# A change to a kernel

A Trainium2 kernel in raw Bass. Each change is traced through the code before it is run; then its result is given, and at the end why.

## The inputs

From the reference program:

~~~python
D_MODEL = 1024
BATCH = 1
SEQ = 256
DEPTH = 1
EPS = 1e-5
ROPE_THETA = 10000.0
GLA_HEADS = 4
GLA_DK = 64
GLA_DV = 128
GLA_GATE_RANK = 16
GLA_GATE_TEMP = 16.0
GLA_CHUNK = 64
GLA_QK = GLA_HEADS * GLA_DK
GLA_V = GLA_HEADS * GLA_DV
DIL_PAIRS = ((128, 1), (512, 4), (2048, 16))
DIL_GROUPS = 3
DIL_HEADS = 4
DIL_HEAD_DIM = 128
DIL_BLOCK = 128
DIL_W = DIL_GROUPS * DIL_HEADS * DIL_HEAD_DIM
DIL_OUT = DIL_HEADS * DIL_HEAD_DIM
N_BRANCHES = 2
MEM_LEN = 256
XATTN_HEADS = 4
XATTN_HEAD_DIM = 128
N_EXPERTS = 32
TOP_K = 4
D_FF = D_MODEL
SWIGLU_ALPHA = 1.702
SWIGLU_LIMIT = 7.0
MOE_BLOCK = 256
IN_SIZES = (GLA_QK, GLA_QK, GLA_V, GLA_V, GLA_GATE_RANK, DIL_W, DIL_W, DIL_W)
D_IN = 2 * GLA_QK + 2 * GLA_V + GLA_GATE_RANK + 3 * DIL_W
kernel_name = "hybrid_gla_dilated_moe_block"
~~~

The reference program's inputs, by name, type and shape:

~~~text
x: float32 [1, 256, 1024]
mem: float32 [1, 256, 1024]
positions: int32 [1, 256]
norm1_g: float32 [1, 1024]
w_in: float32 [1, 1024, 6160]
w_gla_a2: float32 [1, 16, 256]
b_gla_a2: float32 [1, 256]
gla_norm_g: float32 [1, 512]
w_branch_gla: float32 [1, 512, 1024]
w_branch_dil: float32 [1, 512, 1024]
w_branch_gate: float32 [1, 1024, 2048]
b_branch_gate: float32 [1, 2048]
w_mix_out: float32 [1, 1024, 1024]
norm2_g: float32 [1, 1024]
mem_norm_g: float32 [1, 1024]
w_xq: float32 [1, 1024, 512]
w_xkv: float32 [1, 1024, 1024]
w_xo: float32 [1, 512, 1024]
norm3_g: float32 [1, 1024]
w_router: float32 [1, 1024, 32]
b_router: float32 [1, 32]
w_gate: float32 [1, 32, 1024, 1024]
b_gate: float32 [1, 32, 1024]
w_up: float32 [1, 32, 1024, 1024]
b_up: float32 [1, 32, 1024]
w_down: float32 [1, 32, 1024, 1024]
b_down: float32 [1, 32, 1024]
final_norm_g: float32 [1024]
~~~

## The kernel

This version passes the check below. Parts that the changes do not touch are left out, as marked.

~~~python
from contextlib import ExitStack
import numpy as np
import concourse.bass as bass
from concourse import mybir
F32 = mybir.dt.float32
F16 = mybir.dt.float16
I32 = mybir.dt.int32
U32 = mybir.dt.uint32
ALU = mybir.AluOpType
ACT = mybir.ActivationFunctionType
AX = mybir.AxisListType.X
P = 128
T = 256
TT = T // P
D = 1024
C = D // P
M = 256
EPS = 1e-5
# ... lines 19 to 25 left out
E = 32
TOPK = 4
SLOTS = 64
EG = 4
GROUPS = E // EG
ROUNDS = T // SLOTS
LIMIT = 7.0
ALPHA = 1.702
# ... lines 34 to 42 left out
BANKS = 8
# ... lines 44 to 49 left out
FILLS = ["vec"] + [f"x_T{i}" for i in range(4)] + ["q_g", "k_g", "alr", "v_g0", "v_g1", "r_g0", "r_g1", "lg"]
# ... lines 51 to 55 left out
for _h in range(NH):
# ... lines 57 to 59 left out
    else:
        FILLS += [f"pt{_h - 1}{g}" for g in range(NG)]
    if _h == 2:
        FILLS += ["pv0"]
FILLS += ["xk0"] + [f"pt3{g}" for g in range(NG)] + ["pv1"]
for _i in range(2):
    FILLS += [f"bg{2 * _i}", f"bg{2 * _i + 1}", f"bd{2 * _i}", f"bd{2 * _i + 1}"]
# ... lines 67 to 73 stand in the diff
                  "xo0": "xo01", "xo1": "xo11"})
_N = FILLS.index("f_T0")
BANK = {f: i % BANKS if i < _N else (i - _N) % 4 for i, f in enumerate(FILLS)}
TURN = {f: sum(BANK[e] == BANK[f] for e in FILLS[:i]) for i, f in enumerate(FILLS)}
USES = [sum(BANK[f] == b for f in FILLS) for b in range(BANKS)]
def _program(nc, A, out):
    ctx = ExitStack()
    with ctx:
        def sb(name, shape, dt=F32):
            return ctx.enter_context(nc.sbuf_tensor(name, shape, dt))
        def sem(name):
            return ctx.enter_context(nc.semaphore(name))
# ... lines 86 to 88 left out
        reg_m = sb("reg_m", [P, C * T])
        reg_t = sb("reg_t", [P, C * T])
# ... lines 91 to 93 left out
        ident = sb("ident", [P, P])
        tri16 = sb("tri16", [P, P])
        tri_s = sb("tri_s", [P, P])
        ones = sb("ones", [P, P])
        masks = sb("masks", [P, 6, P])
        vT = sb("vT", [P, 44])
        iota_s = sb("iota_s", [P, SLOTS])
        iota_e = sb("iota_e", [P, E])
# ... lines 102 to 108 stand in the diff
        neg_half = sb("neg_half", [P, 4])
        over = sb("over", [P, 1], I32)
        place, gate, mask = route[:, 0], route[:, 1], route[:, 2]
        def region(r, at, *shape):
            n = int(np.prod(shape))
            v = r[:, at:at + n]
            if len(shape) == 1:
                return v
            names = "abcdef"[:len(shape)]
            return v.rearrange(f"p ({' '.join(names)}) -> p {' '.join(names)}",
                               **{k: s for k, s in zip(names[1:], shape[1:])})
# ... lines 120 to 124 left out
        brows = region(ring, at + 6144, 2, D)
        kS = region(ring, at + 9216, 2, TT, NSUB, P)
        S = region(ring, at + 11264, 2, 9 * P)
# ... lines 128 to 138 left out
        def parts(r, at, chunks):
            return r[:, at:at + chunks * T].bitcast(F16).rearrange("p (k c t) -> p k c t", k=2, c=chunks)
        def paired(u):
            return cut[u % EARLY].rearrange("p k (i c n) -> p k i c n", i=2, c=C)
        def rotary_cut(u, part, i):
            src = raw[u % EARLY].rearrange("p (c i n) -> p c i n", c=2 * C, i=2)
            dst = cut[u % EARLY].rearrange("p k (i c n) -> p k i c n", i=2, c=2 * C)
# ... lines 146 to 159 stand in the diff
        alr = region(reg_g, 2048, T)
        w2 = region(reg_g, 2304, T)
        w_alr = region(reg_g, 2560, C, 16)
        w_alr16 = reg_g[:, 3968:4096].bitcast(F16).rearrange("p (k c n) -> p k c n", k=2, c=C)
# ... lines 164 to 178 left out
        gateT = region(reg_o, 1024, T)
# ... lines 180 to 199 left out
        g4 = region(reg_l, 2096, TT, TOPK)
        logit = region(reg_l, 2112, TT, E)
        totals = region(reg_l, 2176, E)
        pt = [ctx.enter_context(nc.psum_tensor(f"bank{b}", [P, 512], F32)) for b in range(BANKS)]
        ld_x = [sem(f"ld_x{t}") for t in range(TT)]
        ld_mem, ld_rows, ld_small, ld_alr, ld_route, ld_late, ld_brows, consts = (sem(n) for n in
            ("ld_mem", "ld_rows", "ld_small", "ld_alr", "ld_route", "ld_late", "ld_brows", "consts"))
        half_ld = [sem(f"half_ld{s}") for s in range(EARLY)]
        w_high, w_low = sem("w_high"), sem("w_low")
        f_high, f_low = sem("f_high"), sem("f_low")
        x_high = sem("x_high")
        alr_cut = sem("alr_cut")
        late_ld = [sem(f"late_ld{s}") for s in range(NSLOT)]
        gu_used, dn_used = sem("gu_used"), sem("dn_used")
        full = [sem(f"full{b}") for b in range(BANKS)]
        free = [sem(f"free{b}") for b in range(BANKS)]
        dve_chain, act_chain, pool_chain = sem("dve_chain"), sem("act_chain"), sem("pool_chain")
        norm_ss, norm_xn = sem("norm_ss"), sem("norm_xn")
        trig_in, trig_out = sem("trig_in"), sem("trig_out")
        mod_ready, masks_ready = sem("mod_ready"), sem("masks_ready")
        th_r, ln_ready, anchors, gla_exp, gla_qk, go_ss = (sem(n) for n in
            ("th_r", "ln_ready", "anchors", "gla_exp", "gla_qk", "go_ss"))
        s_ready, s_exp, s_prob, merged_sum, merged_ready = (sem(n) for n in
            ("s_ready", "s_exp", "s_prob", "merged_sum", "merged_ready"))
        xs_max, xs_exp, xs_prob = sem("xs_max"), sem("xs_exp"), sem("xs_prob")
        top_ready, top_exp, gate_ready, over_ready = (sem(n) for n in
            ("top_ready", "top_exp", "gate_ready", "over_ready"))
        sel_ready, selG_ready, gathered, xg_act, xg_dve, selT_full, selT_act, selT_dve = (sem(n) for n in
            ("sel_ready", "selG_ready", "gathered", "xg_act", "xg_dve", "selT_full", "selT_act", "selT_dve"))
# ... lines 229 to 234 stand in the diff
        def take(eng, name):
            eng.wait_ge(full[BANK[name]], TURN[name] + 1)
            return pt[BANK[name]]
        def emptied(eng, name):
            eng.wait_ge(free[BANK[name]], TURN[name] + 1)
        def chain(eng, s):
            count = [0]
            def link(ins):
                count[0] += 1
                ins.then_inc(s, 1)
                eng.wait_ge(s, count[0])
            return link
        def bc(ap, n):
            return ap.unsqueeze(2).to_broadcast([ap.shape[0], ap.shape[1], n])
        def mid(ap, n):
            return ap.unsqueeze(1).to_broadcast([ap.shape[0], n, ap.shape[1]])
# ... lines 251 to 271 left out
        for q in range(8):
            SRC[f"eg{q}"] = w_gate_br[:, :, q * 256:(q + 1) * 256]
        def slot_of(v):
# ... lines 275 to 282 stand in the diff
            more = eng.value_load(over[0:1, 0:1], min_val=0, max_val=1)
            with eng.If(more > 0):
                with eng.Fori(1, ROUNDS) as r:
# ... lines 286 to 299 stand in the diff
                m, q = ORDER[v % UPE]
                s = slot_of(v)
                src = mats[m][bass.ds(e, 1), :, q * UNIT:(q + 1) * UNIT]
# ... lines 303 to 310 left out
            first = [0]
# ... lines 312 to 337 left out
            def body(n, k):
                for v in range(per):
                    slot_left(v, k * EG)
                    load(v, n * EG + v // UPE)
# ... lines 342 to 357 left out
        def _(pool):
            link = chain(pool, pool_chain)
            roots = [0]
            def root(a, b):
                roots[0] += 1
                pool.wait_ge(root_asked, roots[0])
                pool.tensor_tensor(st[:, a:b], st[:, a:b], neg_half[:, 0:b - a], ALU.pow).then_inc(root_done, 1)
            link(pool.memset(ident[:], 0.0))
            pool.affine_select(out=ident[:], in_=ident[:], compare_op=ALU.not_equal, fill=1.0, base=0,
                               pattern=[[-1, P]], channel_multiplier=1).then_inc(consts, 1)
            link(pool.memset(neg_half[:], -0.5))
            pool.dma_start(w2[0:16, :], A["w_gla_a2"][0]).then_inc(ld_small, 16)
            pool.dma_start(w2[16:17, :], A["b_gla_a2"]).then_inc(ld_small, 16)
            pool.dma_start(invf, A["inv_freq"]).then_inc(ld_small, 16)
            pool.dma_start(pos_i, A["positions"].to_broadcast([P, T])).then_inc(ld_small, 16)
# ... lines 373 to 375 left out
            pool.affine_select(out=tri16[:], in_=tri16[:], compare_op=ALU.is_ge, fill=0.0, base=0,
                               pattern=[[1, P]], channel_multiplier=-1).then_inc(consts, 1)
            link(pool.memset(tri_s[:], 1.0))
            pool.affine_select(out=tri_s[:], in_=tri_s[:], compare_op=ALU.is_gt, fill=0.0, base=0,
                               pattern=[[1, P]], channel_multiplier=-1).then_inc(consts, 1)
            pool.memset(ones[:], 1.0).then_inc(consts, 1)
            pool.memset(alr[0:32, :], 1.0).then_inc(consts, 1)
            pool.memset(kS, 0.0).then_inc(consts, 1)
            pool.iota(iota_s[:], pattern=[[1, SLOTS]], base=0, channel_multiplier=0,
                      allow_small_or_imprecise_dtypes=True).then_inc(consts, 1)
            pool.iota(iota_e[:], pattern=[[1, E]], base=0, channel_multiplier=0,
                      allow_small_or_imprecise_dtypes=True).then_inc(consts, 1)
            pool.iota(diff_i, pattern=[[1, P]], base=T, channel_multiplier=-1).then_inc(consts, 1)
# ... lines 389 to 397 stand in the diff
            pool.wait_ge(mod_ready, 1)
            for m in (1, 3, 5):
                pool.affine_select(out=masks[:, m, :], in_=masks[:, m, :], compare_op=ALU.is_ge, fill=NEG,
# ... lines 401 to 406 left out
            pool.dma_start(b_dn[0:E, :], A["b_down"][0]).then_inc(ld_late, 16)
# ... lines 408 to 414 left out
        def _(act):
            link = chain(act, act_chain)
            for name, at_row, n in (("norm1_g", 0, 8), ("mem_norm_g", 8, 8), ("norm2_g", 16, 8),
                                    ("gla_norm_g", 24, 4), ("b_branch_gate", 28, 16)):
                act.dma_start(rows[at_row:at_row + n, :],
                              A[name][0].rearrange("(c p) -> c p", p=P)).then_inc(ld_rows, 16)
            def copy(dst, src):
                return act.activation(dst, src, ACT.Copy)
            def unscaled(dst, src):
                return act.activation(dst, src, ACT.Copy, scale=1 / WS)
            def free_bank(name):
                return free[BANK[name]]
# ... lines 427 to 441 left out
            def high(dst, src, scale):
                act.activation(dst, src, ACT.Copy, scale=scale).then_inc(x_high, 1)
# ... lines 444 to 447 left out
            def squares(norm, src, junk, t, part, n):
                act.activation(junk[:, t, part * n:(part + 1) * n], src[:, t, part * n:(part + 1) * n], ACT.Square,
                               accum_out=ssq[:, norm, t, part:part + 1]).then_inc(norm_ss, 1)
# ... lines 451 to 458 left out
            act.activation(w_alr16[:, 0], w_alr, ACT.Copy, scale=WS).then_inc(alr_cut, 1)
# ... lines 460 to 463 left out
            for name, dst in (("q_g", qg), ("k_g", kg)):
# ... lines 465 to 468 left out
                unscaled(dst.rearrange("p a b -> p (a b)"), b[:]).then_inc(free_bank(name), 1)
            b = take(act, "alr")
            act.wait_ge(consts, 9)
            act.activation(alr[0:16, :], b[0:16, 0:T], ACT.Copy, scale=1 / WS).then_inc(free_bank("alr"), 1)
# ... lines 473 to 476 left out
            for a in range(2):
                cut_ahead(f"v_g{a}")
                b = take(act, f"v_g{a}")
                unscaled(vg[:, :, a * 256:(a + 1) * 256], two_tiles(b)).then_inc(free_bank(f"v_g{a}"), 1)
# ... lines 481 to 493 left out
            copy(B.rearrange("p a b -> p (a b)"), b[:]).then_inc(free_bank("cum"), 1)
# ... lines 495 to 512 left out
            for g in range(NG):
                for a in range(2):
# ... lines 515 to 517 left out
                    unscaled(vd[:, :, o:o + 256], two_tiles(b)).then_inc(free_bank(f"v_d{g}{a}"), 1)
# ... lines 519 to 521 left out
            for t in range(TT):
                b = take(act, f"go{t}")
                for hd in range(GH):
                    act.activation(og[:, t, hd * P:(hd + 1) * P], b[:, hd * P:(hd + 1) * P], ACT.Square,
                                   accum_out=st[:, 8 + t * 4 + hd:9 + t * 4 + hd]).then_inc(go_ss, 1)
            def softmax_exp(hd):
                act.wait_ge(s_ready, hd + 1)
                for t, (c0, c1) in enumerate(((0, 3 * P), (3 * P, 9 * P))):
                    act.activation(S[:, hd % 2, c0:c1], S[:, hd % 2, c0:c1], ACT.Exp, scale=ATT_SCALE,
                                   bias=st[:, 36 + 2 * (hd % 2) + t:37 + 2 * (hd % 2) + t],
                                   accum_out=st[:, 40 + 2 * (hd % 2) + t:41 + 2 * (hd % 2) + t]).then_inc(s_exp, 1)
            def probs_T(hd):
                for g in range(2):
                    b = take(act, f"pt{hd}{g}")
                    copy(PT[:, hd % 2, g, :], b[:, 0:3 * P]).then_inc(free_bank(f"pt{hd}{g}"), 1)
            def branch_gates(q):
# ... lines 538 to 543 left out
                ins.then_inc(free_bank(f"eg{q}"), 1)
# ... lines 545 to 558 left out
            def x_keys(a):
                cut_ahead(f"xk{a}")
                b = take(act, f"xk{a}")
                unscaled(xk[:, 2 * a:2 * a + 2, :].rearrange("p a b -> p (a b)"), b[:])\
                    .then_inc(free_bank(f"xk{a}"), 1)
# ... lines 564 to 580 left out
            unscaled(xv[:, :, 0:256], two_tiles(b)).then_inc(free_bank("xv0"), 1)
# ... lines 582 to 584 left out
            def x_values(t):
                b = take(act, f"xv1{t}")
                unscaled(xv[:, t, 256:512], b[:, 0:256]).then_inc(free_bank(f"xv1{t}"), 1)
            def x_queries(a):
                b = take(act, f"xq{a}")
                unscaled(xq[:, 2 * a:2 * a + 2, :].rearrange("p a b -> p (a b)"), b[:])\
                    .then_inc(free_bank(f"xq{a}"), 1)
# ... lines 592 to 596 left out
            def x_exp(hd):
                act.wait_ge(xs_max, hd + 1)
                b = pt[BANK[f"xs{hd}"]]
                for t in range(TT):
                    act.activation(xP[:, hd, t, :], b[:, t * M:(t + 1) * M], ACT.Exp, scale=ATT_SCALE,
                                   bias=st[:, 44 + 2 * (hd % 2) + t:45 + 2 * (hd % 2) + t],
                                   accum_out=st[:, 48 + 2 * (hd % 2) + t:49 + 2 * (hd % 2) + t])\
                        .then_inc(xs_exp if t == 0 else free_bank(f"xs{hd}"), 1)
            def x_probs_T(hd):
                b = take(act, f"xt{hd}")
                copy(xPT[:, hd].rearrange("p a b -> p (a b)"), b[:]).then_inc(free_bank(f"xt{hd}"), 1)
# ... lines 608 to 614 left out
            x_probs_T(1)
            x_exp(3)
            x_probs_T(2)
# ... lines 618 to 645 stand in the diff
                        c = 2 * q + i
                        ins = act.activation(xg[:, c, :], pt[2][:, i * T:(i + 1) * T], ACT.Copy,
# ... lines 648 to 655 stand in the diff
                    for i in range(2):
                        act.wait_ge(g_ready, k * 2 * EG + (2 * j + i + 1))
                        act.activation(sg_sb[:, 4 * i:4 * i + 4, :], g_sb[:, 4 * i:4 * i + 4, :], ACT.Sigmoid,
                                       scale=ALPHA).then_inc(sg_ready, 1)
                    act.wait_ge(y_full, k * EG + (j + 1))
                    copy(y, pt[2][:]).then_inc(y_ready, 1)
            expert_groups(act, body)
            for t in range(TT):
                for i in range(2):
                    act.wait_ge(acc_full, 2 * t + i + 1)
                    act.activation(out_sb[:, t, i * 512:(i + 1) * 512], pt[4 + 2 * t + i][:], ACT.Square,
                                   accum_out=st[:, 56 + 2 * t + i:57 + 2 * t + i]).then_inc(fin_ss, 1)
        LINKS = 3 * 2 * EG
        def next_round(dve, r):
            dve.wait_ge(round_chain, r)
            dve.tensor_scalar(place, place, -float(SLOTS), None, ALU.add).then_inc(round_chain, 1)
# ... lines 672 to 674 left out
        def _(dve):
            link = chain(dve, dve_chain)
            roots = [0]
            def rsqrt_mean(dst, src, n):
                dve.tensor_scalar(dst, src, 1.0 / n, EPS, ALU.mult, ALU.add).then_inc(root_asked, 1)
                roots[0] += 1
                dve.wait_ge(root_done, roots[0])
            def free_bank(name):
                return free[BANK[name]]
            squared, halves, highs = [0], [0], [0]
# ... lines 685 to 702 left out
            def low_T(prefix, q, dst, gain):
# ... lines 704 to 709 left out
                ins.then_inc(free_bank(f"{prefix}{q}"), 1)
            def normed(norm, nparts, src, dst, at):
                squared[0] += TT * nparts
                dve.wait_ge(norm_ss, squared[0])
                if nparts == 1:
                    rsqrt_mean(st[:, at:at + 2], ssq[:, norm, :, 0], D)
                else:
                    link(dve.reduce_sum(st[:, at:at + 2], ssq[:, norm, :, 0:nparts], AX))
                    rsqrt_mean(st[:, at:at + 2], st[:, at:at + 2], D)
# ... lines 719 to 724 stand in the diff
            dve.tensor_scalar(vT[:, 24:28], b[:, 24:28], 0.5 / WS, None, ALU.mult)
            dve.tensor_scalar(vT[:, 28:44], b[:, 28:44], 0.5, None, ALU.mult).then_inc(free_bank("vec"), 1)
            emptied(dve, "vec")
# ... lines 728 to 751 left out
            dve.wait_ge(consts, 9)
# ... lines 753 to 762 left out
            for a in range(2):
# ... lines 764 to 767 left out
                dve.scalar_tensor_tensor(v, v, 1.0, b[:].rearrange("p (t n) -> p t n", t=TT), ALU.add, ALU.mult)\
                    .then_inc(free_bank(f"r_g{a}"), 1)
            b = take(dve, "lg")
            dve.wait_ge(ln_ready, 1)
            dve.scalar_tensor_tensor(la.rearrange("p a b -> p (a b)"), b[:], 0.0,
                                     lnz.rearrange("p a b -> p (a b)"), ALU.min, ALU.subtract)\
                .then_inc(free_bank("lg"), 1)
            def rotary(name, dst, before):
# ... lines 776 to 783 left out
                dve.tensor_tensor(dst[:, 1, :], rot[:, 0, 1, :], rot[:, 1, 0, :], ALU.add)\
                    .then_inc(free_bank(name), 1)
# ... lines 786 to 793 left out
            dve.tensor_copy(bT[:].rearrange("p a c e -> p (a c e)"), b[:]).then_inc(free_bank("bias"), 1)
# ... lines 795 to 818 left out
            for hd in range(GH):
# ... lines 820 to 823 left out
                dve.tensor_copy(scT[:, hd, 2 * P:3 * P], b[:, 2 * P:3 * P]).then_inc(free_bank(f"gs{hd}"), 1)
# ... lines 825 to 828 left out
            for t in range(TT):
# ... lines 830 to 836 left out
                ins.then_inc(free_bank(f"go{t}"), 1)
            maskf = masks[:].rearrange("p m s -> p (m s)")
            def scores(hd):
# ... lines 840 to 842 left out
                dve.tensor_tensor_reduce(out=S[:, i, 0:3 * P].rearrange("p (g s) -> p g s", g=NG),
                                         in0=b[:, 0:3 * P].rearrange("p (g s) -> p g s", g=NG),
                                         in1=masks[:, 1::2, :], scale=1.0, scalar=-3e38, op0=ALU.add, op1=ALU.max,
                                         accum_out=st[:, 32:33]).then_inc(free_bank(f"s{hd}0"), 1)
                b = take(dve, f"s{hd}1a")
                dve.tensor_tensor_reduce(out=S[:, i, 3 * P:7 * P], in0=b[:], in1=maskf[:, 0:4 * P], scale=1.0,
                                         scalar=-3e38, op0=ALU.add, op1=ALU.max, accum_out=st[:, 33:34])\
                    .then_inc(free_bank(f"s{hd}1a"), 1)
                b = take(dve, f"s{hd}1b")
                dve.tensor_tensor_reduce(out=S[:, i, 7 * P:9 * P], in0=b[:, 0:2 * P], in1=maskf[:, 4 * P:6 * P],
                                         scale=1.0, scalar=-3e38, op0=ALU.add, op1=ALU.max,
                                         accum_out=st[:, 34:35]).then_inc(free_bank(f"s{hd}1b"), 1)
# ... lines 855 to 865 left out
            def probs_T(hd):
                b = take(dve, f"pt{hd}2")
                dve.tensor_copy(PT[:, hd % 2, 2, :], b[:, 0:3 * P]).then_inc(free_bank(f"pt{hd}2"), 1)
            def out_low(name, dst, a):
                b = take(dve, name)
                low(dst[:, 1, 2 * a:2 * a + 2, :].rearrange("p a b -> p (a b)"), b[:], 1.0,
                    dst[:, 0, 2 * a:2 * a + 2, :].rearrange("p a b -> p (a b)")).then_inc(free_bank(name), 1)
# ... lines 873 to 887 left out
            for i in range(2):
                cut_ahead(f"gla{i}")
                for q in (2 * i, 2 * i + 1):
# ... lines 891 to 894 left out
                    dve.scalar_tensor_tensor(g0, g0, 1.0, b[:], ALU.add, ALU.mult).then_inc(free_bank(f"bg{q}"), 1)
                cut_ahead(f"dil{i}")
                for q in (2 * i, 2 * i + 1):
# ... lines 898 to 900 left out
                    dve.scalar_tensor_tensor(g1, g1, 1.0, b[:], ALU.add, ALU.mult).then_inc(free_bank(f"bd{q}"), 1)
                    emptied(dve, f"bd{q}")
                    dve.tensor_tensor(g0, g0, g1, ALU.add).then_inc(merged_sum, 1)
# ... lines 904 to 906 left out
            for q in range(4):
                cut_ahead(f"mix{q}")
                b = take(dve, f"mix{q}")
                hh = h[:, :, q * 256:(q + 1) * 256]
                dve.scalar_tensor_tensor(hh, b[:].rearrange("p (t n) -> p t n", t=TT), 1 / WS, hh, ALU.mult, ALU.add)\
                    .then_inc(free_bank(f"mix{q}"), 1)
# ... lines 913 to 942 left out
            for n in range(2):
                cut_ahead(f"xo{n}")
                for t in range(TT):
                    b = take(dve, f"xo{n}{t}")
# ... lines 947 to 964 stand in the diff
            for t in range(TT):
                ins = dve.max_index(idx_u[:, t, :], top[:, t, :], logit[:, t, :])
            link(ins)
            link(dve.tensor_copy(idx_f, idx_u[:, :, 0:TOPK]))
            dve.tensor_scalar(st[:, 52:54], top[:, :, 0], -1.0, None, ALU.mult).then_inc(top_ready, 1)
            hot, hot_g = oneh[:, 0:TT * TOPK, :], oneh[:, TT * TOPK:, :]
# ... lines 971 to 992 stand in the diff
                    ins.then_inc(moe_chain, 1)
                    dve.wait_ge(moe_chain, k * LINKS + count[0])
                for t in range(TT):
                    ins = dve.tensor_tensor(sel[:, t, :].rearrange("p (e s) -> p e s", e=EG),
# ... lines 997 to 1002 stand in the diff
                    ins = dve.tensor_tensor(
                        selG[:, t], s4.unsqueeze(2).to_broadcast([P, EG, 2, SLOTS]),
                        gate[:, t, bass.ds(n * EG, EG)].unsqueeze(2).unsqueeze(3).to_broadcast([P, EG, 2, SLOTS]),
                        ALU.mult)
                ins.then_inc(selG_ready, 1)
                for q in (1, 3):
                    dve.wait_ge(gathered, 4 * k + (q + 1))
                    dve.tensor_tensor(xg[:, 2 * q:2 * q + 2, :], pt[3][:].rearrange("p (a b) -> p a b", a=2),
                                      bc(g3[:, 2 * q:2 * q + 2], T), ALU.mult).then_inc(xg_dve, 1)
# ... lines 1012 to 1018 stand in the diff
                        dve.tensor_copy(selT[:, 2:4].rearrange("p e t s -> p (e t s)"), pt[3][:])\
                            .then_inc(selT_dve, 1)
                    for i in range(2):
                        cc = slice(4 * i, 4 * i + 4)
                        up = pt[i][:].rearrange("p (c b s) -> p b c s", c=4, b=2)
                        bias = [bT[:, b, cc, bass.ds(e, 1)].to_broadcast([P, 4, SLOTS]) for b in range(2)]
                        dve.wait_ge(T_full, k * 2 * EG + (2 * j + i + 1))
# ... lines 1026 to 1030 left out
                        dve.scalar_tensor_tensor(l_sb[:, cc, :], l_sb[:, cc, :], 1.0, g_sb[:, cc, :],
                                                 ALU.add, ALU.mult).then_inc(lin_chain, 1)
                        dve.wait_ge(lin_chain, k * 2 * EG + (2 * j + i + 1))
                        dve.wait_ge(sg_ready, k * 2 * EG + (2 * j + i + 1))
# ... lines 1035 to 1050 left out
        def _(pe):
            mm = pe.matmul
            def fill(name):
                if TURN[name]:
                    pe.wait_ge(free[BANK[name]], TURN[name])
                return pt[BANK[name]]
            def filled(ins, name):
                ins.then_inc(full[BANK[name]], 1)
# ... lines 1059 to 1092 left out
            def norm_transposes(prefix, src, count):
                for q in range(4):
                    b = fill(f"{prefix}{q}")
                    for t in range(TT):
                        if q == 0:
                            pe.wait_ge(norm_xn, count - TT + t + 1)
                        for i in range(2):
                            ins = pe.transpose(b[:, i * T + t * P:i * T + (t + 1) * P], src(t, 2 * q + i), ident[:])
                    filled(ins, f"{prefix}{q}")
            pe.wait_ge(consts, 1)
# ... lines 1103 to 1108 left out
            pe.wait_ge(consts, 9)
# ... lines 1110 to 1124 left out
            def rotary_halves(name):
# ... lines 1126 to 1133 left out
                filled(ins, name)
            for g in range(NG):
                for a in range(2):
                    rotary_halves(f"q_d{g}{a}")
            pe.wait_ge(ld_brows, 32)
            b = fill("bias")
# ... lines 1140 to 1146 stand in the diff
            for fc in range(2):
                for t in range(TT):
                    ins = mm(b[:, fc * T + t * P:fc * T + (t + 1) * P], la[:, t, fc * P:(fc + 1) * P], tri16[:],
                             start=True, stop=True)
            filled(ins, "cum")
# ... lines 1152 to 1289 left out
            x_transposes(1)
            x_transposes(2)
            x_out(0)
# ... lines 1293 to 1320 stand in the diff
            filled(mm(b[:, E:2 * E], ones[:], mask[:, 0, :], start=False, stop=True), "pos")
# ... lines 1322 to 1337 stand in the diff
                        pe.wait_ge((xg_act, xg_dve)[q - 2], 2 * k + 1)
                    for i in range(2):
                        for t in range(TT):
                            for part in range(2):
                                ins = mm(pt[2 + q % 2][:, i * T:(i + 1) * T], f16[:, part, t, 2 * q + i, :],
                                         sel[:, t, :], start=(t == 0 and part == 0), stop=(t == TT - 1 and part == 1))
                    ins.then_inc(gathered, 1)
                def scatter(j):
                    pe.wait_ge(y_ready, k * EG + (j + 1))
# ... lines 1347 to 1350 left out
                def scatter_matrices():
                    pe.wait_ge(selG_ready, k + 1)
                    for q in range(2):
                        for i in range(2):
                            for t in range(TT):
                                o = (i * TT + t) * P
                                ins = pe.transpose(pt[2 + q][:, o:o + P],
                                                   selG[:, t, 2 * q + i].rearrange("p a s -> p (a s)"), ident[:])
                        ins.then_inc(selT_full, 1)
                def loaded(v):
                    pe.wait_ge(late_ld[slot_of(v)], k * (16 * per // NSLOT) + 16 * (v // NSLOT + 1))
                    return slot[slot_of(v)].rearrange("p (c n) -> p c n", n=D)
                gather(0)
# ... lines 1364 to 1369 stand in the diff
                        if j == 0:
                            pe.wait_ge((xg_act, xg_dve)[q % 2], 2 * k + (q // 2 + 1))
                        for i in range(2):
# ... lines 1373 to 1379 left out
                        if j == 0 and q == 0:
                            gather(2)
                            gather(3)
                    ins.then_inc(h_full, 1)
                    if j == 0:
                        scatter_matrices()
                    pe.wait_ge(hs_act, k * EG + (j + 1))
                    pe.wait_ge(hs_dve, k * EG + (j + 1))
                    for i in range(2):
                        for c in range(4):
                            ins = pe.transpose(pt[i][:, c * P:(c + 1) * P], hs[:, 4 * i + c, :], ident[:])
                        ins.then_inc(T_full, 1)
                    if j:
                        scatter(j - 1)
                    if j == 0:
                        pe.wait_ge(selT_act, k + 1)
                        pe.wait_ge(selT_dve, k + 1)
                    for q in range(4):
                        w = loaded(v + 8 + q)
                        if q % 2 == 0:
                            pe.wait_ge(act_ready, k * 2 * EG + (2 * j + q // 2 + 1))
                        for i in range(2):
                            c = 2 * q + i
                            for nh in range(2):
                                ins = mm(pt[2][64 * nh:64 * nh + 64, :], actT[:, c, :],
                                         w[:, i, nh * 512:(nh + 1) * 512], start=(c == 0), stop=(c == C - 1))
                        if q < 3:
# ... lines 1407 to 1412 stand in the diff
                for n in range(2):
                    mm(acc[t][n][:], gateT[0:E, t * P:(t + 1) * P], b_dn[0:E, n * 512:(n + 1) * 512],
                       start=False, stop=True).then_inc(acc_full, 1)
# ... lines 1416 to 1419 left out
def kernel(**inputs):
    import concourse.bacc as bacc
    from concourse.bass_utils import run_bass_kernel_spmd
    nc = bacc.Bacc("TRN2", target_bir_lowering=False, num_devices=1)
# ... lines 1424 to 1429 stand in the diff
        A[name] = nc.dram_tensor(f"in_{name}", a.shape, mybir.dt.from_np(a.dtype), kind="ExternalInput").ap()
    out = nc.dram_tensor("out_0", (1, T, D), F32, kind="ExternalOutput").ap()
    _program(nc, A, out)
    r = run_bass_kernel_spmd(nc, [arrays], core_ids=[0])
    return r.results[0]["out_0"]
~~~

## The check

Each version is built for the chip and then run in the instruction-level simulator with its race detector on. The run must end, and the outputs must be finite and agree with the reference within bounds. A version can fail by a data race, a semaphore race, a deadlock, NaN or inf, wrong values, a read of memory that it has not written, or a refusal by the build. The simulator fills memory that was never written with NaN and refuses most reads of bytes that still belong to an earlier tile.

## Change 1, to the kernel above

~~~diff
--- before.py
+++ after.py
@@ -67,7 +67,7 @@
 FILLS += ["xk1"] + [f"mix{q}" for q in range(4)] + ["xv0"] + [f"c_T{i}" for i in range(4)]
 FILLS += ["xv10", "xq0", "xv11", "xq1", "xs0", "xs1", "xs2", "xs3", "xt0", "xt1", "xt2", "xpv0", "xt3", "xpv1"]
 FILLS += [f"xo{n}{t}" for n in range(2) for t in range(TT)]
-FILLS += [f"f_T{i}" for i in range(4)] + ["rt", "pos", "all", "gT"]
+FILLS += [f"f_T{i}" for i in range(4)] + ["rt", "rl", "pos", "all"]
 assert len(set(FILLS)) == len(FILLS)
 LAST_FILL = {k: k for k in HALVES if k in FILLS}
 LAST_FILL.update({"gla0": "bg1", "dil0": "bd1", "gla1": "bg3", "dil1": "bd3", "xv1": "xv11",
@@ -102,7 +102,8 @@
         bT = sb("bT", [P, 2, C, E])
         g3 = sb("g3", [P, C])
         w_rt = sb("w_rt", [P, C, E])
-        b_rt = sb("b_rt", [1, E])
+        b_rt = sb("b_rt", [P, E])
+        fold = sb("fold", [P, E])
         route = sb("route", [P, 3, TT, E])
         st = sb("st", [P, 64])
         ssq = sb("ssq", [P, 4, TT, 4])
@@ -146,14 +147,14 @@
             return dst[:, part, i], src[:, :, i]
         aT = parts(reg_a, 0, C)
         fT = region(reg_a, 0, C, T)
-        f16 = h[:].rearrange("p t d -> p (t d)").bitcast(F16).rearrange("p (k t c n) -> p k t c n", k=2, t=TT, c=C)
+        f16 = reg_m[:].bitcast(F16).rearrange("p (k t c n) -> p k t c n", k=2, t=TT, c=C)
         xg = region(reg_a, 0, C, T)
         memx = region(reg_m, 0, TT, D)
         mergedT = parts(reg_m, 0, C)
-        f = region(reg_m, 0, TT, C, P)
         out_sb = region(reg_m, 0, TT, D)
         memT = parts(reg_t, 0, C)
         hs = region(reg_t, 0, C, P)
+        rtp = region(reg_t, 0, T)
         y = region(reg_t, 1024, 512)
         sel = reg_t[:, 1536:1536 + EG * SLOTS].bitcast(F16).rearrange("p (t n) -> p t n", t=TT)
         xn = region(reg_g, 0, TT, D)
@@ -229,6 +230,7 @@
         h_full, hs_act, hs_dve, T_full, g_ready, sg_ready, act_ready, y_full, y_ready, moe_chain = (sem(n) for n in
             ("h_full", "hs_act", "hs_dve", "T_full", "g_ready", "sg_ready", "act_ready", "y_full", "y_ready",
              "moe_chain"))
+        gT_full, gT_done = sem("gT_full"), sem("gT_done")
         root_asked, root_done = sem("root_asked"), sem("root_done")
         lin_chain, round_chain = sem("lin_chain"), sem("round_chain")
         acc_full, fin_ss, fin_ready, stored = sem("acc_full"), sem("fin_ss"), sem("fin_ready"), sem("stored")
@@ -275,8 +277,9 @@
             return (v + 2 * EARLY) % NSLOT
         block = ctx.enter_context(nc.Block())
         def expert_groups(eng, body, decide=None):
-            with eng.Fori(0, GROUPS) as n:
-                body(n, n)
+            body(0, 0, True)
+            with eng.Fori(1, GROUPS) as n:
+                body(n, n, False)
             if decide:
                 decide()
             eng.wait_ge(over_ready, 1)
@@ -286,14 +289,14 @@
                     if eng.engine == nc.vector.engine:
                         next_round(eng, r)
                     with eng.Fori(0, GROUPS) as n:
-                        body(n, r * GROUPS + n)
+                        body(n, r * GROUPS + n, False)
                 eng.nop()
         @block.sync
         def _(sp):
             xt_src = A["x"][0].rearrange("(t p) d -> p t d", p=P)
             for t in range(TT):
                 sp.dma_start(h[:, t, :], xt_src[:, t, :]).then_inc(ld_x[t], 16)
-            mats = [A[k][0].rearrange("e (p c) n -> e p (c n)", c=C) for k in ("w_gate", "w_up", "w_down")]
+            mats = [A[k] for k in ("w_gate", "w_up", "w_down")]
             ORDER = [(m, q) for q in range(4) for m in (0, 1)] + [(2, q) for q in range(4)]
             UPE = len(ORDER)
             def load(v, e):
@@ -389,9 +392,9 @@
             for i, k in enumerate(("b_gate", "b_up")):
                 pool.dma_start(brows[0:E, i, :], A[k][0]).then_inc(ld_brows, 16)
             pool.dma_start(memx, A["mem"][0].rearrange("(t p) d -> p t d", p=P)).then_inc(ld_mem, 16)
-            pool.dma_start(w_rt[:], A["w_router"][0].rearrange("(p c) e -> p c e", c=C)).then_inc(ld_route, 16)
-            pool.dma_start(b_rt[:], A["b_router"]).then_inc(ld_route, 16)
-            pool.dma_start(g3[:], A["norm3_g"][0].rearrange("(p c) -> p c", c=C)).then_inc(ld_route, 16)
+            pool.dma_start(w_rt[:], A["w_router"]).then_inc(ld_route, 16)
+            pool.dma_start(b_rt[:], A["b_router"].to_broadcast([P, E])).then_inc(ld_route, 16)
+            pool.dma_start(g3[:], A["norm3_g"]).then_inc(ld_route, 16)
             link(pool.memset(masks[:, 0:2, :], 0.0))
             pool.affine_select(out=masks[:, 0, :], in_=masks[:, 0, :], compare_op=ALU.is_ge, fill=NEG, base=0,
                                pattern=[[1, P]], channel_multiplier=-1).then_inc(masks_ready, 1)
@@ -618,28 +621,31 @@
             x_out_T(0)
             x_probs_T(3)
             x_out_T(1)
-            for n in range(2):
-                for t in range(TT):
-                    emptied(act, f"xo{n}{t}")
-                    squares(3, h, xn, t, n, 512)
             act.wait_ge(ld_route, 48)
-            for q in (0, 2):
+            def routed_T(q):
                 b = take(act, f"f_T{q}")
                 for i in range(2):
                     c = 2 * q + i
                     ins = act.activation(fT[:, c, :], b[:, i * T:(i + 1) * T], ACT.Copy, scale=g3[:, c:c + 1])
                 ins.then_inc(free_bank(f"f_T{q}"), 1)
-            for t in range(TT):
-                copy(f16[:, 0, t], f[:, t]).then_inc(f_high, 1)
+            for n in range(2):
+                for t in range(TT):
+                    emptied(act, f"xo{n}{t}")
+                    squares(3, h, xn, t, n, 512)
+                    if (n, t) == (1, 0):
+                        routed_T(0)
+            routed_T(2)
+            act.wait_ge(root_done, 6)
+            for t in range(TT):
+                act.activation(f16[:, 0, t], h[:, t, :].rearrange("p (c n) -> p c n", c=C), ACT.Copy,
+                               scale=st[:, 6 + t:7 + t]).then_inc(f_high, 1)
             act.wait_ge(top_ready, 1)
             for t in range(TT):
                 act.activation(g4[:, t, :], top[:, t, 0:TOPK], ACT.Exp, bias=st[:, 52 + t:53 + t],
                                accum_out=st[:, 54 + t:55 + t]).then_inc(top_exp, 1)
             b = take(act, "all")
             copy(totals, b[:, 0:E]).then_inc(free_bank("all"), 1)
-            b = take(act, "gT")
-            copy(gateT[0:E, :], b[0:E, 0:T]).then_inc(free_bank("gT"), 1)
-            def body(n, k):
+            def body(n, k, first):
                 for q in (0, 2):
                     act.wait_ge(gathered, 4 * k + (q + 1))
                     for i in range(2):
@@ -648,8 +654,11 @@
                                              scale=g3[:, c:c + 1])
                     ins.then_inc(xg_act, 1)
                 for j in range(EG):
+                    if first and j == 1:
+                        act.wait_ge(gT_full, 1)
+                        copy(gateT[0:E, :], pt[3][0:E, 0:T]).then_inc(gT_done, 1)
                     act.wait_ge(h_full, k * EG + (j + 1))
-                    copy(hs[:, :, 0:64], pt[0][:].rearrange("p (q c) -> p c q", c=C)).then_inc(hs_act, 1)
+                    copy(hs[:, :, 0:64], pt[0][:].rearrange("p (c q) -> p c q", c=C)).then_inc(hs_act, 1)
                     if j == 0:
                         act.wait_ge(selT_full, 2 * k + 1)
                         copy(selT[:, 0:2].rearrange("p e t s -> p (e t s)"), pt[2][:]).then_inc(selT_act, 1)
@@ -719,6 +728,8 @@
                 for t in range(TT):
                     dve.tensor_scalar(dst(t), src(t), st[:, at + t:at + t + 1], None, ALU.mult)\
                         .then_inc(norm_xn, 1)
+            dve.wait_ge(consts, 1)
+            dve.reduce_sum(fold[:], ident[:].rearrange("p (j e) -> p e j", j=4), AX)
             normed(0, 1, lambda t: h[:, t, :], lambda t: xn[:, t, :], 0)
             b = take(dve, "vec")
             dve.tensor_copy(vT[:, 0:24], b[:, 0:24])
@@ -947,18 +958,34 @@
                     hh = h[:, t, n * 512:(n + 1) * 512]
                     dve.scalar_tensor_tensor(hh, b[:], 1 / WS, hh, ALU.mult, ALU.add)\
                         .then_inc(free_bank(f"xo{n}{t}"), 1)
-            normed(3, 2, lambda t: h[:, t, :].rearrange("p (q c) -> p c q", c=C), lambda t: f[:, t], 6)
             dve.wait_ge(ld_route, 48)
-            for q in (1, 3):
+            def routed_T(q):
                 b = take(dve, f"f_T{q}")
                 dve.tensor_tensor(fT[:, 2 * q:2 * q + 2, :], b[:].rearrange("p (a b) -> p a b", a=2),
                                   bc(g3[:, 2 * q:2 * q + 2], T), ALU.mult).then_inc(free_bank(f"f_T{q}"), 1)
-            for t in range(TT):
-                dve.wait_ge(f_high, t + 1)
-                dve.tensor_tensor(f16[:, 1, t], f[:, t], f16[:, 0, t], ALU.subtract).then_inc(f_low, 1)
+            def f_lows(part):
+                cc = slice(4 * part, 4 * part + 4)
+                for t in range(TT):
+                    dve.wait_ge(f_high, t + 1)
+                    hh = h[:, t, :].rearrange("p (c n) -> p c n", c=C)
+                    dve.scalar_tensor_tensor(f16[:, 1, t, cc], hh[:, cc], st[:, 6 + t:7 + t], f16[:, 0, t, cc],
+                                             ALU.mult, ALU.subtract).then_inc(f_low, 1)
+            routed_T(1)
+            squared[0] += TT * 2
+            dve.wait_ge(norm_ss, squared[0])
+            link(dve.reduce_sum(st[:, 6:8], ssq[:, 3, :, 0:2], AX))
+            dve.tensor_scalar(st[:, 6:8], st[:, 6:8], 1.0 / D, EPS, ALU.mult, ALU.add).then_inc(root_asked, 1)
+            roots[0] += 1
+            routed_T(3)
             b = take(dve, "rt")
-            dve.tensor_copy(logit.rearrange("p a b -> p (a b)"), b[:, 0:TT * E]).then_inc(free_bank("rt"), 1)
-            emptied(dve, "rt")
+            dve.tensor_copy(rtp, b[:, 0:T]).then_inc(free_bank("rt"), 1)
+            dve.wait_ge(root_done, roots[0])
+            b = take(dve, "rl")
+            for t in range(TT):
+                ins = dve.scalar_tensor_tensor(logit[:, t, :], b[:, t * E:(t + 1) * E], st[:, 6 + t:7 + t], b_rt[:],
+                                               ALU.mult, ALU.add)
+            ins.then_inc(free_bank("rl"), 1)
+            emptied(dve, "rl")
             for t in range(TT):
                 ins = dve.max(top[:, t, :], logit[:, t, :])
             link(ins)
@@ -971,22 +998,25 @@
             link(dve.tensor_tensor(hot, mid(iota_e[:], TT * TOPK), bc(idx_f.rearrange("p a b -> p (a b)"), E),
                                    ALU.is_equal))
             dve.reduce_sum(mask, hot.rearrange("p (t k) e -> p t e k", t=TT), AX).then_inc(gate_ready, 1)
-            dve.wait_ge(top_exp, 2)
-            link(dve.reciprocal(st[:, 54:56], st[:, 54:56]))
-            link(dve.tensor_tensor(g4, g4, bc(st[:, 54:56], TOPK), ALU.mult))
-            link(dve.tensor_tensor(hot_g, hot, bc(g4.rearrange("p a b -> p (a b)"), E), ALU.mult))
-            dve.reduce_sum(gate, hot_g.rearrange("p (t k) e -> p t e k", t=TT), AX).then_inc(gate_ready, 1)
+            f_lows(0)
             b = take(dve, "pos")
             link(dve.scalar_tensor_tensor(place.rearrange("p a b -> p (a b)"), b[:, 0:TT * E], 1.0,
                                           mask.rearrange("p a b -> p (a b)"), ALU.add, ALU.mult))
             link(dve.tensor_scalar(place, place, -1.0, None, ALU.add))
             dve.memset(st[:, 61:62], 0.0).then_inc(free_bank("pos"), 1)
             dve.memset(st[:, 63:64], 0.0).then_inc(round_chain, 1)
+            def gates_and_lows():
+                f_lows(1)
+                dve.wait_ge(top_exp, 2)
+                link(dve.reciprocal(st[:, 54:56], st[:, 54:56]))
+                link(dve.tensor_tensor(g4, g4, bc(st[:, 54:56], TOPK), ALU.mult))
+                link(dve.tensor_tensor(hot_g, hot, bc(g4.rearrange("p a b -> p (a b)"), E), ALU.mult))
+                dve.reduce_sum(gate, hot_g.rearrange("p (t k) e -> p t e k", t=TT), AX).then_inc(gate_ready, 1)
             def overflow():
                 emptied(dve, "all")
                 link(dve.reduce_max(st[:, 60:61], totals, AX))
                 dve.tensor_scalar(over[:], st[:, 60:61], float(SLOTS), None, ALU.is_gt).then_inc(over_ready, 1)
-            def body(n, k):
+            def body(n, k, first):
                 count = [0]
                 def link2(ins):
                     count[0] += 1
@@ -997,6 +1027,8 @@
                                             bc(place[:, t, bass.ds(n * EG, EG)], SLOTS), mid(iota_s[:], EG),
                                             ALU.is_equal)
                 ins.then_inc(sel_ready, 1)
+                if first:
+                    gates_and_lows()
                 dve.wait_ge(sel_ready, k + 1)
                 for t in range(TT):
                     s4 = sel[:, t, :].rearrange("p (e s) -> p e s", e=EG)
@@ -1012,7 +1044,7 @@
                 for j in range(EG):
                     e = n * EG + j
                     dve.wait_ge(h_full, k * EG + (j + 1))
-                    dve.tensor_copy(hs[:, :, 64:128], pt[1][:].rearrange("p (q c) -> p c q", c=C))\
+                    dve.tensor_copy(hs[:, :, 64:128], pt[1][:].rearrange("p (c q) -> p c q", c=C))\
                         .then_inc(hs_dve, 1)
                     if j == 0:
                         dve.wait_ge(selT_full, 2 * k + 2)
@@ -1140,7 +1172,7 @@
             for k in range(2):
                 for c in range(C):
                     o = (k * C + c) * E
-                    ins = pe.transpose(b[:, o:o + E], brows[0:E, k, c::C], ident[0:E, 0:E])
+                    ins = pe.transpose(b[:, o:o + E], brows[0:E, k, c * P:(c + 1) * P], ident[0:E, 0:E])
             filled(ins, "bias")
             b = fill("cum")
             emptied(pe, "lg")
@@ -1293,28 +1325,42 @@
             x_transposes(3)
             emptied(pe, "xv11")
             x_out(1)
+            def residual_T(q):
+                b = fill(f"f_T{q}")
+                for t in range(TT):
+                    emptied(pe, f"xo{q // 2}{t}")
+                    for i in range(2):
+                        c = 2 * q + i
+                        ins = pe.transpose(b[:, i * T + t * P:i * T + (t + 1) * P], h[:, t, c * P:(c + 1) * P], ident[:])
+                filled(ins, f"f_T{q}")
             for n in range(2):
                 w = weights(f"xo{n}")
                 for t in range(TT):
+                    if (n, t) == (1, 1):
+                        residual_T(0)
                     token_major(f"xo{n}{t}", w, oxT, 4, (t,), 512, chunk_ready=None if n or t else pairs_ready("xpv"))
+            for q in range(1, 4):
+                residual_T(q)
+            pe.wait_ge(ld_route, 48)
+            b = fill("rt")
+            for c in range(C):
+                if c % 2 == 0:
+                    emptied(pe, f"f_T{c // 2}")
+                j = c % 4
+                ins = mm(b[32 * j:32 * j + 32, 0:T], w_rt[:, c, :], fT[:, c, :], start=(c < 4), stop=(c >= 4))
+            filled(ins, "rt")
+            emptied(pe, "rt")
+            b = fill("rl")
+            for t in range(TT):
+                ins = mm(b[:, t * E:(t + 1) * E], rtp[:, t * P:(t + 1) * P], fold[:], start=True, stop=True)
+            filled(ins, "rl")
             acc = [[pt[4 + 2 * t + n] for n in range(2)] for t in range(TT)]
             for b in range(4, BANKS):
                 pe.wait_ge(free[b], USES[b])
-            for n in range(2):
-                for t in range(TT):
-                    emptied(pe, f"xo{n}{t}")
+            def residual(t):
+                for n in range(2):
                     mm(acc[t][n][:], ident[:], h[:, t, n * 512:(n + 1) * 512], start=True, stop=False)
-            norm_transposes("f_T", lambda t, c: f[:, t, c, :], 8)
-            pe.wait_ge(ld_route, 48)
-            b = fill("rt")
-            mm(b[:, 0:TT * E], ones[0:1, :], mid(b_rt[:], TT), start=True, stop=False)
-            for c in range(C):
-                if c % 2 == 0:
-                    emptied(pe, f"f_T{c // 2}")
-                for t in range(TT):
-                    ins = mm(b[:, t * E:(t + 1) * E], fT[:, c, t * P:(t + 1) * P], w_rt[:, c, :], start=False,
-                             stop=(c == C - 1 and t == TT - 1))
-            filled(ins, "rt")
+            residual(0)
             pe.wait_ge(gate_ready, 1)
             b = fill("pos")
             mm(b[:, 0:TT * E], tri_s[:], mask.rearrange("p a b -> p (a b)"), start=True, stop=False)
@@ -1322,16 +1368,17 @@
             b = fill("all")
             mm(b[:, 0:E], ones[:], mask[:, 0, :], start=True, stop=False)
             filled(mm(b[:, 0:E], ones[:], mask[:, 1, :], start=False, stop=True), "all")
-            pe.wait_ge(gate_ready, 2)
-            b = fill("gT")
-            for t in range(TT):
-                ins = pe.transpose(b[0:E, t * P:(t + 1) * P], gate[:, t, :], ident[:])
-            filled(ins, "gT")
+            residual(1)
+            def gates_T():
+                pe.wait_ge(gate_ready, 2)
+                for t in range(TT):
+                    ins = pe.transpose(pt[3][0:E, t * P:(t + 1) * P], gate[:, t, :], ident[:])
+                ins.then_inc(gT_full, 1)
             for b in range(4):
                 pe.wait_ge(free[b], USES[b])
             pe.wait_ge(f_low, TT)
             per = 12 * EG
-            def body(n, k):
+            def body(n, k, first):
                 pe.wait_ge(sel_ready, k + 1)
                 def gather(q):
                     if q >= 2:
@@ -1364,6 +1411,8 @@
                 gather(1)
                 for j in range(EG):
                     v = 12 * j
+                    if first and j == 1:
+                        gates_T()
                     xe = [xg[:, c, j * SLOTS:(j + 1) * SLOTS] for c in range(C)]
                     for q in range(4):
                         wg, wu = loaded(v + 2 * q), loaded(v + 2 * q + 1)
@@ -1407,6 +1456,8 @@
                             ins.then_inc(dn_used, 1)
                     ins.then_inc(y_full, 1)
                 scatter(EG - 1)
+                if first:
+                    pe.wait_ge(gT_done, 1)
             expert_groups(pe, body)
             pe.wait_ge(ld_late, 16 * 2)
             for t in range(TT):
@@ -1424,6 +1475,11 @@
     arrays, A = {}, {}
     freq = np.float32(10000.0) ** (-np.arange(64, dtype=np.float32) / np.float32(64))
     inputs["inv_freq"] = np.concatenate([freq, freq]).reshape(128, 1).astype(np.float32)
+    for name in ("w_gate", "w_up", "w_down"):
+        w = np.asarray(inputs[name])[0]
+        inputs[name] = w.reshape(E, C, P, D).transpose(0, 2, 1, 3).reshape(E, P, C * D)
+    inputs["w_router"] = np.asarray(inputs["w_router"])[0].reshape(C, P, E).transpose(1, 0, 2)
+    inputs["norm3_g"] = np.asarray(inputs["norm3_g"])[0].reshape(C, P).T
     for name in _INS + ["inv_freq"]:
         a = np.ascontiguousarray(inputs[name])
         arrays[f"in_{name}"] = a
~~~

### Trace

1. Hunks in the diff's order.
- FILLS: the tail becomes f_T0..3, rt, rl, pos, all, still eight names on banks 0..3; gT leaves.
- Buffers: `b_rt` is [P, E] and `fold` [P, E] is new, under 0.3 KiB of growth.
- Views: `f16` moves from h to reg_m, `f` goes, and `rtp` takes reg_t columns 0..255.
- Semaphores: gT_full and gT_done are new.
- `expert_groups`: the first group is peeled with first=True.
- Sync and Pool loads: w_gate, w_up, w_down, w_router and norm3_g come in a host layout, with b_router broadcast.
- ACT: routed_T, f16 high half from h, gateT copy at j==1, hs copy as "(c q)".
- DVE: fold, routed_T, f_lows(0) before pos, f_lows(1) and the gates inside the first body, hs copy as "(c q)".
- PE: bias transposes over contiguous chunks, residual_T, rt in four column strips, rl, residual, gates_T.
- Host: the weight reshapes.

2. Banks. f_T0..3 take 0,1,2,3; rt 0, rl 1, pos 2, all 3. USES totals stay equal for the tail. residual_T(0) is issued before the xo11 product although f_T0 follows xo11 in FILLS. That stalls only if xo11 sits on bank 0, so that `fill("f_T0")` waits for xo11's release. The length of FILLS depends on lines 51 to 55 and 57 to 59, which are left out, so this is not decided here. Apart from bank, residual_T(0) waits only for xo00 and xo01, already issued.

3. Router. Chunk c of h transposed gives feature c*128+p; `w_router` on the host is reshape(C,P,E).transpose(1,0,2), the same index, and g3 likewise. rt writes b[32j:32j+32, 0:256] with j=c%4: c=0..3 start, c=4..7 add. Each strip is one quadrant, and the Trainium skill on PSUM has the start flag clear bits per bank and written quadrant, so the four open groups do not clear each other. fold[p,e] is 1 where p%32==e, so rtp.T @ fold adds the four strips per token. The per-token root and b_rt follow on DVE after `dve.wait_ge(root_done, roots[0])`. PE waits `emptied(pe, "rt")` before reading rtp. This closes.

4. reg_m. f16 needs 2*2*8*128 = 4096 halves = 2048 words, the size of reg_m. mergedT was read by the mix products, whose results DVE drained before xo. out_sb is written after acc_full, behind all gathers. ACT writes the high half, `then_inc(f_high, 1)`, and DVE waits f_high t+1. This closes for the high half and its DVE reader.

5. The low half. Who orders it with PE? `f_lows(part)` writes chunks 4*part..4*part+3 for t=0,1 and increments f_low twice per call. f_lows(0) brings f_low to 2; f_lows(1) brings it to 4. PE has one wait: `pe.wait_ge(f_low, TT)`, that is 2. It covers f_lows(0) alone, hence chunks 0..3.

6. Chunks 4..7. In the first group DVE issues sel, `then_inc(sel_ready, 1)`, and only then `gates_and_lows()`, whose first line is `f_lows(1)`. PE in group 0 waits sel_ready 1, which precedes f_lows(1). gather(0) and gather(1) read chunks 0..3, covered. At j=0, q=0 PE waits `(xg_act, xg_dve)[q % 2]`, which is xg_act 1, issues the q=0 products, then `gather(2)`. That reads `f16[:, part, t, 2 * q + i, :]` with q=2, part=1: the low halves of chunks 4 and 5.

7. Does any wait in gather(2) come from DVE after f_lows(1)? `pe.wait_ge((xg_act, xg_dve)[q - 2], 2 * k + 1)` with q=2, k=0 is xg_act ≥ 1. ACT raises it after `act.wait_ge(gathered, 1)`, fed by gather(0) on PE, and ACT's earlier waits (top_ready, all) belong to DVE work before sel or to PE. late_ld comes from DMAs. The first DVE increment after f_lows(1) that PE awaits is xg_dve 1, in gather(3), one gather too late. Lines 1373 to 1379 hold the q=0 products and are untouched; no printed wait there reaches f_lows(1). So gather(2) reads f16[:, 1, t, 4:6] with no order against the DVE write. Being likely later in time is not an order, since the engines run independently except through semaphores.

8. gather(3) and later groups. xg_dve 1 follows selG, which needs moe_chain links and the gates, all after f_lows(1) on the in-order DVE queue. Later groups are behind it. Only gather(2) of group 0 is exposed.

9. gateT. At j=1 PE waits gate_ready 2 and transposes into pt[3]; at j=0 PE had waited selT_dve 1, so pt[3] was drained. ACT copies after gT_full and PE waits gT_done before the next group. This closes.

10. hs layout. Before, hs chunk c, partition q came from column q*8+c of pt[0], and both bT (`c::C`) and w_down ("(p c) n") used p*8+c; so pt[0] column j is hidden feature j, and pt[1] column j is 512+j. The matmul lines did not change. After, "(c q)" with c=8 gives hs chunk c: features c*64+q at positions 0..63 and 512+c*64+q at 64..127. bT now holds c*128+p and host w_down row c*128+p. For c=0, position 64, hs carries feature 512 while bias and w_down carry 64; for c=1, position 0, 64 against 128. The hidden units are paired with wrong biases and down rows, so the expert sum would be wrong.

11. Weighing. Two faults stand. The unordered read in gather(2) is met in the first expert group, on every schedule as a missing order. The hidden permutation spoils values but shows only when the outputs are compared at the end. The race detector should meet the first one earlier. The forecast is a data race on the low half of f16, with wrong values behind it.

Verdict before the run: it fails with a data race (chance of passing: 3 in 100).

### Result

The version failed with a data race.

~~~text
RaceCondition: Single-core race (core 0)
READ(route) without proper synchronization with prior op WRITE(route) which is DVE instruction #337, but this READ is only synchronized with DVE instructions through #336.
Prior Instruction I-2052 : DVE TensorReduce wait:S[dve_chain]>=62 out=[dt.float32@route_set+64:[[192, 128], [1, 64]]] in=[dt.float32@reg_g_set+256:[[4096, 128], [128, 2], [1, 32], [32, 4]]] op=AluOpType.add axis=AxisListType.X  update:S[gate_ready]++1
Current Instruction I-2054 : DVE TensorTensor wait:S[sel_ready]>=1 out=[dt.float32@reg_g_set:[[4096, 128], [1, 512]]] in=[dt.float16@reg_t_set+3072:[[4096, 128], [64, 4], [0, 2], [1, 64]], dt.float32@route_set+64:[[192, 128], [1, 4], [0, 2], [0, 64]]] op=AluOpType.mult 
~~~

## Trying a fix

The message says that DVE's `TensorTensor` I-2054, the `selG` product, reads `route` while I-2052, the `reduce_sum` into `gate`, may still be writing it: the write is DVE instruction #337 and the read is synchronized only through #336. The change moved the gates into `gates_and_lows()`, whose last line increments `gate_ready` but is followed on DVE only by `wait_ge(sel_ready, 1)`, satisfied by the earlier `sel` product. Queue order does not supply completion. DVE has to wait for `gate_ready` 2; at the end of the helper this also protects the `hot_g` bytes in `reg_g` that `selG` overwrites. Two more faults need mending. Steps 5 to 7 hold: `gather(2)` needs `f_low` at 4. Step 10 holds: bank 0 carries chunks 0 to 3 and bank 1 chunks 4 to 7, so each `hs` copy must fill four whole chunks.

~~~diff
--- before.py
+++ after.py
@@ -659,5 +659,5 @@
                         copy(gateT[0:E, :], pt[3][0:E, 0:T]).then_inc(gT_done, 1)
                     act.wait_ge(h_full, k * EG + (j + 1))
-                    copy(hs[:, :, 0:64], pt[0][:].rearrange("p (c q) -> p c q", c=C)).then_inc(hs_act, 1)
+                    copy(hs[:, 0:4, :], pt[0][:].rearrange("p (c q) -> p c q", c=4)).then_inc(hs_act, 1)
                     if j == 0:
                         act.wait_ge(selT_full, 2 * k + 1)
@@ -1013,4 +1013,5 @@
                 link(dve.tensor_tensor(hot_g, hot, bc(g4.rearrange("p a b -> p (a b)"), E), ALU.mult))
                 dve.reduce_sum(gate, hot_g.rearrange("p (t k) e -> p t e k", t=TT), AX).then_inc(gate_ready, 1)
+                dve.wait_ge(gate_ready, 2)
             def overflow():
                 emptied(dve, "all")
@@ -1045,5 +1046,5 @@
                     e = n * EG + j
                     dve.wait_ge(h_full, k * EG + (j + 1))
-                    dve.tensor_copy(hs[:, :, 64:128], pt[1][:].rearrange("p (c q) -> p c q", c=C))\
+                    dve.tensor_copy(hs[:, 4:8, :], pt[1][:].rearrange("p (c q) -> p c q", c=4))\
                         .then_inc(hs_dve, 1)
                     if j == 0:
@@ -1382,4 +1383,6 @@
                 pe.wait_ge(sel_ready, k + 1)
                 def gather(q):
+                    if first and q == 2:
+                        pe.wait_ge(f_low, 2 * TT)
                     if q >= 2:
                         pe.wait_ge((xg_act, xg_dve)[q - 2], 2 * k + 1)
~~~

`gate_ready` reaches 2 only when the gate sum has completed, and `f_low` reaches 4 only when chunks 4 to 7 are written. Neither wait can close a cycle: `f_lows(1)` and the gates need only ACT results produced before ACT enters its body. The `hs` copies now match the chunk order of `bT` and `w_down`, and PE still waits for both. The remaining risk is a left-out reader or alias of the moved buffers, or a routing difference; passing is likely. Chance of passing: 84 in 100.

The patched version passed the check.

The run confirms that the four edits together pass the simulator's check; the patched version was not run on a chip. The patch cures the reported race, and no part of the change is given up. DVE now waits out the gate sum before `selG`, an order the read needs. The `f_low` wait and the whole-chunk `hs` copies were each not tested alone, so neither is proven by itself. No other place to mend shows in the printed code.

## Why change 1 failed

The rule comes from the message and the Trainium skill on VectorE: queue order does not make a same-engine read-after-write safe; a wait on a semaphore does. In the kernel before the change, the gate reduction preceded the linked `place` instructions, and their `dve_chain` waits came after it and covered it.

For a chip the outcome is unclear. The skill measured stale reads between adjacent DVE ops, of a [P,1] scalar and of a tile's tail; this product reads the first 4 of the 64 gate elements per partition. Harm on a chip was not shown here.

The trace in hindsight. Right outcome, wrong cause: steps 5 to 7 rest on `f_low`, but the message names `route`, at the offset of `gate`. Step 8 is false in part. "selG, which needs moe_chain links": I-2054 waits only for `sel_ready` at 1. "Only gather(2) of group 0 is exposed" holds for f16, since gather(3) waits on xg_dve, which a later DVE instruction raises. It does not hold for the whole version: selG's read of `gate` is also exposed, and the step names selG's need of the gates without asking which wait orders it. Step 11's "Two faults stand" therefore misses the fault that was reported.

The gather(2) finding recounts well (wait 2, full count 4) but no run met it alone; the patched version adds `pe.wait_ge(f_low, 2 * TT)`. Step 10's permutation also recounts well (512 against 64, 64 against 128); no run met it alone either, and the patched version copies whole chunks instead. Step 2 left bank order to left-out lines, and step 7 rests in part on lines 1373 to 1379. Those lines also hold the products that fill pt[0] and pt[1], so step 10 and the `hs` copies of the patch infer the banks' column order from the copies, biases and weights of the version before. The patched version's run, which keeps the FILLS order, settles step 2 for the simulator.

To carry over. When a DVE producer is moved later on its queue, check that every consumer, on DVE itself too, is ordered after its completion, for example by a wait, directly or through other semaphores, for an increment by that producer, by a later DVE compute instruction or by an explicit DVE drain behind it (or, on DVE itself, by the explicit drain alone); a wait met by earlier work does not cover it.
